# A change to a kernel

A Trainium2 kernel in raw Bass. Each change is traced through the code before it is run; then its result is given, and at the end why.

## The inputs

From the reference program:

~~~python
D_MODEL = 1024
BATCH = 1
SEQ = 512
DEPTH = 1
CHUNK = 64
Q_BLOCK = 128
N_HEADS = 8
HEAD_DIM = 64
ATTN_WIDTH = N_HEADS * 2 * HEAD_DIM
POOL_WINDOWS = (2, 4, 8, 16)
POOL_GROUP = 128
N_POOL_GROUPS = len(POOL_WINDOWS)
POOL_WIDTH = N_POOL_GROUPS * POOL_GROUP
IN_WIDTH = 3 * ATTN_WIDTH + POOL_WIDTH
N_BRANCHES = 2
N_BUCKETS = 32
MAX_DISTANCE = 128
MEM_LEN = 256
X_HEADS = 4
X_HEAD_DIM = D_MODEL // X_HEADS
N_EXPERTS = 32
TOP_K = 4
D_FF = D_MODEL
SWIGLU_ALPHA = 1.702
SWIGLU_LIMIT = 7.0
MOE_BLOCK = 128
EPS = 1e-6
kernel_name = "hybrid_diffattn_pool_moe_chunk_causal"
_drawn_inputs = setup_inputs
def setup_inputs(seed: int = 0) -> dict:
    key = jax.random.key(seed)
    ks = iter(jax.random.split(key, 40))
    L = DEPTH
    f32 = jnp.float32
    def nrm(shape, scale):
        return jax.random.normal(next(ks), shape, f32) * scale
    def gain(shape):
        return 1.0 + nrm(shape, 0.05)
    return {
        "x": nrm((BATCH, SEQ, D_MODEL), 1.0),
        "mem": nrm((BATCH, MEM_LEN, D_MODEL), 1.0),
        "norm_mix_g": gain((L, D_MODEL)),
        "w_in": nrm((L, D_MODEL, IN_WIDTH), D_MODEL ** -0.5),
        "lambda_q1": nrm((L, HEAD_DIM), 0.1),
        "lambda_k1": nrm((L, HEAD_DIM), 0.1),
        "lambda_q2": nrm((L, HEAD_DIM), 0.1),
        "lambda_k2": nrm((L, HEAD_DIM), 0.1),
        "rel_bias": nrm((N_BUCKETS, N_HEADS), 0.5),
        "subln_g": gain((L, 2 * HEAD_DIM)),
        "w_attn_up": nrm((L, ATTN_WIDTH, D_MODEL), ATTN_WIDTH ** -0.5),
        "pool_mix": nrm((L, N_POOL_GROUPS, POOL_GROUP, POOL_GROUP), POOL_GROUP ** -0.5),
        "pool_scale": 1.0 + nrm((L, POOL_WIDTH), 0.1),
        "w_pool_up": nrm((L, POOL_WIDTH, D_MODEL), POOL_WIDTH ** -0.5),
        "w_gate": nrm((L, D_MODEL, N_BRANCHES * D_MODEL), D_MODEL ** -0.5),
        "b_gate": nrm((L, N_BRANCHES * D_MODEL), 0.1),
        "w_out": nrm((L, D_MODEL, D_MODEL), D_MODEL ** -0.5),
        "norm_x_g": gain((L, D_MODEL)),
        "norm_mem_g": gain((L, D_MODEL)),
        "w_xq": nrm((L, D_MODEL, D_MODEL), D_MODEL ** -0.5),
        "w_xkv": nrm((L, D_MODEL, 2 * D_MODEL), D_MODEL ** -0.5),
        "w_xo": nrm((L, D_MODEL, D_MODEL), D_MODEL ** -0.5),
        "norm_ffn_g": gain((L, D_MODEL)),
        "w_router": nrm((L, D_MODEL, N_EXPERTS), D_MODEL ** -0.5),
        "b_router": nrm((L, N_EXPERTS), 0.01),
        "w_gu": nrm((L, N_EXPERTS, D_MODEL, 2 * D_FF), D_MODEL ** -0.5),
        "b_gu": nrm((L, N_EXPERTS, 2 * D_FF), 0.01),
        "w_down": nrm((L, N_EXPERTS, D_FF, D_MODEL), D_FF ** -0.5),
        "b_down": nrm((L, N_EXPERTS, D_MODEL), 0.01),
        "final_norm_g": gain((D_MODEL,)),
    }
def setup_inputs(seed=0):
    import zlib
    import numpy as np
    out = dict(_drawn_inputs(seed))
    spreads = {}
    factors = {'norm_x_g': 4.396, 'b_gu': 8.0, 'b_down': 8.0}
    for name, (base, spread) in spreads.items():
        noise = np.random.default_rng([zlib.crc32(name.encode()), seed]).standard_normal(out[name].shape)
        drawn = base * np.exp(spread * noise) if base else spread * noise
        out[name] = __import__('jax').numpy.asarray(drawn.astype(out[name].dtype))
    for name, factor in factors.items():
        out[name] = (out[name] * factor).astype(out[name].dtype)
    return out
~~~

## The kernel

This version passes the check below. Parts that the changes do not touch are left out, as marked.

~~~python
import math
from contextlib import ExitStack
import concourse.bass as bass
from concourse import mybir
from concourse.alu_op_type import AluOpType as ALU
F32 = mybir.dt.float32
F32R = mybir.dt.float32r
BF16 = mybir.dt.bfloat16
I32 = mybir.dt.int32
U32 = mybir.dt.uint32
ACT = mybir.ActivationFunctionType
AX = mybir.AxisListType
P = 128
D = 1024
KT = D // P
T = 512
TT = T // P
HEADS = 8
HD = 64
WINDOWS = (2, 4, 8, 16)
PAD = 16
CHUNK = 64
MEM = 256
# ... lines 24 to 31 left out
RELW = 640
# ... lines 33 to 35 left out
RING = 4
RAWS = 6
QTS = (0, 3, 1, 2)
UW = 2048
# ... lines 40 to 46 stand in the diff
    def __init__(self, name, c, index, first_unit, units, emptier, order):
        self.name, self.c, self.index = name, c, index
        self.first_unit, self.units = first_unit, units
        self.end_unit = first_unit + units
        self.emptier = emptier
        self.emptied = order + 1
        self.bank = 4 * (index % 2)
# ... lines 54 to 60 stand in the diff
    return chunks, unit
CHUNKS, DENSE_UNITS = plan_chunks()
assert DENSE_UNITS % RING == 0
OF = {name: [c for c in CHUNKS if c.name == name] for name, *_ in GROUPS}
# ... lines 65 to 80 left out
def vec_column(name):
    at = 0
    for n, rows in VEC_ROWS:
        if n == name:
            return at
        at += rows
    raise KeyError(name)
def build(nc, A, out):
    with ExitStack() as ctx:
        def at(name, kb, shape, dt=F32):
            return nc.alloc_sbuf_tensor_at(name, shape, dt, offset=SB0 + int(kb * KB))
# ... lines 92 to 100 left out
        def sem(name):
            return ctx.enter_context(nc.semaphore(name))
# ... lines 103 to 105 left out
        whi = at("whi", 32, [P, RING, UW], F32R)
        wlo = at("wlo", 64, [P, RING, UW], F32R)
        hThi = at("hThi", 96, [P, KT, T], F32R)
        hTlo = at("hTlo", 112, [P, KT, T], F32R)
        mergedhi = at("mergedhi", 96, [P, KT, T], F32R)
        mergedlo = at("mergedlo", 112, [P, KT, T], F32R)
        hxThi = at("hxThi", 96, [P, KT, T], F32R)
# ... lines 113 to 119 stand in the diff
        branch = at("branch", 128, [P, KT, T])
        kT = at("kT", 144, [P, HEADS, T])
        v = at("v", 160, [P, TT, D])
        aThi = at("aThi", 144, [P, HEADS, T], F32R)
        aTlo = at("aTlo", 160, [P, HEADS, T], F32R)
        gate1 = at("gate1", 144, [P, KT, T])
        X = at("X", 160, [P, TT, D])
        kxT = at("kxT", 128, [P, KT, MEM])
        vx = at("vx", 136, [P, MEM // P, D])
        xn = at("xn", 144, [P, TT, D])
        mixT = at("mixT", 176, [P, 4, T])
# ... lines 131 to 134 left out
        wts = at("wts", 196, [P, 2, T])
        wtsT = at("wtsT", 200, [P, 2, 4, P])
# ... lines 137 to 144 stand in the diff
        qxT = at("qxT", 176, [P, KT, T])
        pT = at("pT", 192, [P, 2, 2, T])
# ... lines 147 to 150 left out
        junk_ffn = at("junk_ffn", 192, [P, D])
        gain_ffn = at("gain_ffn", 128, [P, D])
# ... lines 153 to 166 left out
        ident = small("ident", [P, P])
        ones = small("ones", [P, P])
        lower = small("lower", [P, P])
        vecT = small("vecT", [P, 53])
        wr = small("wr", [P, KT, E])
        stat = small("stat", [P, 5, 4])
# ... lines 173 to 176 left out
        newton = small("newton", [P, 2, HEADS * TT])
        gsub = lam4[:, 5:6]
# ... lines 179 to 208 left out
        base = later("base", [P, E])
# ... lines 210 to 233 left out
        poolw = at("poolw", 200, [P, 4, P])
        ps = ctx.enter_context(nc.psum_tensor("ps", [P, 8, 512], F32))
        hf_rows = nc.dram_tensor("hf_rows", [T, D], F32, kind="Internal").ap()
        slot_table = nc.dram_tensor("slot_table", [BLOCKS * CAP, 1], I32, kind="Internal").ap()
        y_rows = nc.dram_tensor("y_rows", [(E + EXTRA) * CAP, D], F32, kind="Internal").ap()
        bias_rows = nc.dram_tensor("bias_rows", [HEADS, P, RELW], F32, kind="Internal").ap()
        raw_landed = [sem(f"raw_landed{i}") for i in range(RAWS)]
        hi_done, lo_done, unit_used = sem("hi_done"), sem("lo_done"), sem("unit_used")
        act_emptied, dve_emptied = sem("act_emptied"), sem("dve_emptied")
        x_in = [sem(f"x_in{t}") for t in range(TT)]
        vecs_in, lam_in, rel_in, first_in, poolw_in, mem_in, x_again, wr_in = (
            sem(n) for n in ("vecs_in", "lam_in", "rel_in", "first_in", "poolw_in", "mem_in", "x_again", "wr_in"))
        gains_in, braw_in = sem("gains_in"), sem("braw_in")
        const_step, const_ready = sem("const_step"), sem("const_ready")
        chain = sem("chain")
        vec_ps, vec_ready = sem("vec_ps"), sem("vec_ready")
        sq_done, norm_ready, turned, turn_hi, turn_lo = (
            sem(n) for n in ("sq_done", "norm_ready", "turned", "turn_hi", "turn_lo"))
# ... lines 252 to 254 left out
        pool_ready, pool_ps, mix_ready, mix_hi, mix_lo = (
            sem(n) for n in ("pool_ready", "pool_ps", "mix_ready", "mix_hi", "mix_lo"))
# ... lines 257 to 259 left out
        a_normed, aT_ps, aT_hi, aT_lo = (sem(n) for n in ("a_normed", "aT_ps", "aT_hi", "aT_lo"))
# ... lines 261 to 263 left out
        bias3_ready, hf_ready, hf_stored, hfT_ps, hfT_ready = (
            sem(n) for n in ("bias3_ready", "hf_ready", "hf_stored", "hfT_ps", "hfT_ready"))
        rl_ps, top_sub, top_exp, chosen_ready, rank_ps, count_ps, dest_ready, ctl_ready = (
            sem(n) for n in ("rl_ps", "top_sub", "top_exp", "chosen_ready", "rank_ps", "count_ps", "dest_ready",
                             "ctl_ready"))
# ... lines 269 to 274 stand in the diff
            sem(n) for n in ("idx_copied", "gathered", "x_turned", "x_hi", "x_ready"))
        sel_gu_ready, sel_dn_ready, gu_biased, dn_biased = (
            sem(n) for n in ("sel_gu_ready", "sel_dn_ready", "gu_biased", "dn_biased"))
        glu_ready, gu_read, sig_ready, t_ready, hid_ready, a_turned, a_hi, a_ready = (
            sem(n) for n in ("glu_ready", "gu_read", "sig_ready", "t_ready", "hid_ready", "a_turned",
# ... lines 280 to 284 left out
        NORM_X, NORM_MEM, NORM_HX, NORM_FFN, NORM_OUT = range(5)
        SQ_BEFORE = {NORM_X: 0, NORM_MEM: TT, NORM_HX: TT + 2, NORM_FFN: 2 * TT + 2}
# ... lines 287 to 290 left out
        UNITS = [(ch, h) for ch in CHUNKS for h in range(ch.units)]
# ... lines 292 to 351 left out
        def _(pool):
# ... lines 353 to 386 left out
            pool.dma_start(y_rows[E * CAP:, :].rearrange("(b s) d -> s b d", s=CAP),
                           zeros[:, :].unsqueeze(1).broadcast_to([P, EXTRA, D])).then_inc(y_zeroed, 16)
            pool.wait_ge(mix_lo, 4)
# ... lines 390 to 396 stand in the diff
                pool.dma_start(braw[E * n:E * n + E, 0:2 * D], A["b_gu"][0]).then_inc(braw_in, 16)
                pool.dma_start(braw[E * n:E * n + E, 2 * D:3 * D], A["b_down"][0]).then_inc(braw_in, 16)
            pool.wait_ge(xo_ps, 2 * XH)
            pool.dma_start(gain_ffn[:, :], A["norm_ffn_g"][0:1, :].broadcast_to([P, D])).then_inc(gains_in, 16)
# ... lines 401 to 479 left out
        def _(act):
            s = nc.scalar
            prepared = [0]
            def prep(u):
                act.wait_ge(raw_landed[u % RING], landed(u))
                if u >= RING:
                    act.wait_ge(unit_used, u - RING + 1)
                s.activation(whi[:, u % RING, :], raw[:, u % RING, :], ACT.Copy).then_inc(hi_done, 1)
            def prep_to(end):
                while prepared[0] < min(end, DENSE_UNITS + RING):
# ... lines 490 to 503 stand in the diff
                if extra:
                    act.wait_ge(*extra)
                for i in range(last):
                    ins = tile(i, ps[:, ch.bank + i, :])
                ins.then_inc(act_emptied, 1)
# ... lines 509 to 513 left out
            for t in range(TT):
                act.wait_ge(x_in[t], 16)
                if t > 0:
                    act.wait_ge(sq_done, t)
                s.activation(junk0[:, :], x_raw[:, t, :], ACT.Square, accum_out=stat[:, NORM_X, t:t + 1]
                             ).then_inc(sq_done, 1)
            prep_to(2)
# ... lines 521 to 527 stand in the diff
            act.wait_ge(biasrep_out, 16)
            for ch in OF["k"]:
                read_chunk(ch, lambda i, b: s.activation(kT[:, 4 * ch.c + i, :], b, ACT.Copy))
            for ch in OF["v"]:
# ... lines 532 to 539 stand in the diff
                    for m in range(2):
                        s.activation(zexp[:, it % 2, m, 0:n], zexp[:, it % 2, m, 0:n], ACT.Exp,
# ... lines 542 to 552 left out
                if 0 <= st < STEPS:
# ... lines 554 to 556 left out
                        act.wait_ge(asq_ready, st)
                    s.activation(asq[:, :], qa[:, h, qt * P:(qt + 1) * P], ACT.Square,
# ... lines 559 to 565 stand in the diff
            for ch in OF["g0"]:
                read_chunk(ch, lambda i, b: s.activation(
                    branch[:, 4 * ch.c + i, :], b, ACT.Sigmoid, bias=vecT[:, bg + 4 * ch.c + i:bg + 4 * ch.c + i + 1]))
# ... lines 569 to 585 stand in the diff
            for ch in OF["xk"]:
                read_chunk(ch, lambda i, b: s.activation(kxT[:, 4 * ch.c + i, :], b[:, 0:MEM], ACT.Copy),
# ... lines 588 to 598 stand in the diff
                for j in range(2):
                    act.wait_ge(xo_ps, 2 * h + j + 1)
                    s.activation(oThi[:, 2 * h + j, :], ps[:, 4 + j, :], ACT.Copy).then_inc(xo_hi, 1)
            for it in range(XH * TT + 1):
# ... lines 603 to 607 left out
                if 0 <= st < XH * TT:
# ... lines 609 to 612 left out
                    s.activation(pT[:, h % 2, :, qt * P:(qt + 1) * P], ps[:, 2 + st % 2, 0:MEM].rearrange(
                        "p (k q) -> p k q", k=2), ACT.Copy).then_inc(xpT_ready, 1)
# ... lines 615 to 631 stand in the diff
                act.wait_ge(raw_landed[m % RAWS], raw_value)
                act.wait_ge(unit_used, used_value)
                s.activation(whi[:, m % RING, :], raws[m % RAWS], ACT.Copy).then_inc(hi_done, 1)
# ... lines 635 to 691 left out
        def _(dve):
# ... lines 693 to 699 left out
            def prep_to(end):
                while prepared[0] < min(end, DENSE_UNITS + RING):
                    u = prepared[0]
                    dve.wait_ge(hi_done, u + 1)
                    v_.tensor_tensor(wlo[:, u % RING, :], raw[:, u % RING, :], whi[:, u % RING, :].bitcast(F32),
                                     ALU.subtract).then_inc(lo_done, 1)
                    prepared[0] += 1
            def rstd(sums, width):
                n = sums.shape[-1]
                y, t = newton[:, 0, 0:n], newton[:, 1, 0:n]
                link(v_.tensor_scalar(sums, sums, 1.0 / width, EPS, ALU.mult, ALU.add))
                link(v_.tensor_scalar(y.bitcast(I32), sums.bitcast(I32), -0.5, float(0x5F3759DF), ALU.mult, ALU.add))
                for _ in range(4):
                    link(v_.scalar_tensor_tensor(out=t, in0=y, scalar=-0.5, in1=y, op0=ALU.mult, op1=ALU.mult))
                    link(v_.tensor_tensor(t, t, sums, ALU.mult))
# ... lines 715 to 735 stand in the diff
                                              ALU.mult, ALU.add, lam4[:, n:n + 1])
            ins.then_inc(lam_dots, 1)
            dve.wait_ge(lam_exp, 1)
            link(v_.tensor_tensor(lam4[:, 4:5], lam4[:, 3:4], lam4[:, 2:3], ALU.subtract))
            link(v_.tensor_scalar(lam4[:, 4:5], lam4[:, 4:5], -LAM_INIT, None, ALU.add))
            prep_to(2)
# ... lines 742 to 748 stand in the diff
            dve.wait_ge(first_in, 16)
            for g, w in enumerate(WINDOWS):
                cur, spare = 0, [1, 2]
                ins = v_.tensor_copy(padded[0][:, PAD:], ps[:, ch.bank + g, :])
# ... lines 753 to 768 left out
                v_.tensor_tensor(mixT[:, g, 0:PAD], tmp[:, PAD:2 * PAD], padded[0][:, PAD:2 * PAD],
                                 ALU.subtract).then_inc(pool_ready, 1)
                dve.wait_ge(pool_ready, g + 1)
            prep_to(OF["v"][-1].end_unit + RING - 2)
# ... lines 773 to 783 stand in the diff
                    dve.wait_ge(logits_ps, it + 1)
                    dve.wait_ge(bias_masked, h + 1)
                    for m in range(2):
                        v_.tensor_tensor_reduce(zexp[:, b, m, 0:n], ps[:, 2 * b + m, 0:n], relbias[:, h % 2, T - n:T],
                                                1.0, -3e38, ALU.add, ALU.max, att[:, b, m:m + 1]).then_inc(z_ready, 1)
# ... lines 789 to 809 left out
            for h in range(HEADS):
                o = qa[:, h, :].rearrange("p (q d) -> p q d", q=TT)
                v_.tensor_tensor(o, o, ssa[:, h * TT:(h + 1) * TT].unsqueeze(2).broadcast_to([P, TT, P]),
# ... lines 813 to 819 stand in the diff
                dve.wait_ge(mix_hi, i + 1)
                v_.tensor_tensor(mixlo[:, i, :], mixT[:, i, :], mixhi[:, i, :].bitcast(F32),
                                 ALU.subtract).then_inc(mix_lo, 1)
            prep_to(OF["g0"][-1].end_unit + RING)
            for ch in OF["ya"]:
                dve.wait_ge(act_emptied, OF["g0"][ch.c].emptied)
                dve.wait_ge(unit_used, ch.end_unit)
                for i in range(4):
                    c = branch[:, 4 * ch.c + i, :]
                    ins = v_.tensor_tensor(c, ps[:, ch.bank + i, :], c, ALU.mult)
# ... lines 830 to 837 stand in the diff
                dve.wait_ge(unit_used, ch.end_unit)
                for i in range(4):
                    c = gate1[:, 4 * ch.c + i, :]
                    ins = v_.tensor_tensor(c, ps[:, ch.bank + i, :], c, ALU.mult)
                ins.then_inc(dve_emptied, 1)
                dve.wait_ge(dve_emptied, ch.emptied)
                prep_to(ch.end_unit + RING)
# ... lines 845 to 866 stand in the diff
                    dve.wait_ge(xo_hi, 2 * h + j + 1)
                    v_.tensor_tensor(oTlo[:, 2 * h + j, :], ps[:, 4 + j, :], oThi[:, 2 * h + j, :].bitcast(F32),
                                     ALU.subtract).then_inc(xo_lo, 1)
# ... lines 870 to 886 left out
            link(v_.tensor_tensor(braw[:, :], braw[:, :], btmp[:, :], ALU.subtract))
            link(v_.tensor_copy(btmp[:, :], braw[:, :]))
# ... lines 889 to 907 stand in the diff
            for t in range(TT):
                link(v_.max(top8[:, t, :], logit[:, t, :]))
            for t in range(TT):
                ins = v_.max_index(topi[:, t, :], top8[:, t, :], logit[:, t, :])
# ... lines 912 to 944 left out
            link(v_.tensor_tensor(own[:, :], upto[:, 16:], own[:, :], ALU.subtract))
            link(v_.scalar_tensor_tensor(out=base[:, :], in0=own[:, :], scalar=float(CAP), in1=over_base[:, :],
# ... lines 947 to 952 stand in the diff
                                     ALU.is_equal, ALU.mult).then_inc(first_sel_ready, 1)
# ... lines 954 to 1044 left out
        def _(pe):
            t_ = nc.tensor
            def split_product(dst, first, second, start, stop):
                t_.matmul(dst, first[0], second[0], start=start, stop=False)
                t_.matmul(dst, first[0], second[1], start=False, stop=False)
                return t_.matmul(dst, first[1], second[0], start=False, stop=stop)
            def free_banks(ch):
                if ch.index >= 2:
                    old = CHUNKS[ch.index - 2]
                    pe.wait_ge(act_emptied if old.emptier == "act" else dve_emptied, old.emptied)
            def dense(ch, act_hi, act_lo, feature_major, ready=None, n=T, tiles=4):
                free_banks(ch)
                kts = 4 * ch.units
# ... lines 1058 to 1064 stand in the diff
                        for i in range(tiles):
                            if feature_major:
                                col = kk * 512 + i * P
                                first = (whi[:, u % RING, col:col + P], wlo[:, u % RING, col:col + P])
                                second = (act_hi[:, k, 0:n], act_lo[:, k, 0:n])
                                dst = ps[:, ch.bank + i, 0:n]
                            else:
                                first = (act_hi[:, k, i * P:(i + 1) * P], act_lo[:, k, i * P:(i + 1) * P])
                                second = (whi[:, u % RING, kk * 512:kk * 512 + 512],
                                          wlo[:, u % RING, kk * 512:kk * 512 + 512])
# ... lines 1075 to 1092 stand in the diff
            dense(OF["q"][1], hThi, hTlo, True)
            for ch in OF["k"]:
                dense(ch, hThi, hTlo, True)
            for ch in OF["v"]:
# ... lines 1097 to 1105 stand in the diff
                h, qt = st // TT, QTS[st % TT]
                n = P * (qt + 1)
                if st >= 2:
                    pe.wait_ge(z_ready, 2 * (st - 1))
                for m in range(2):
                    mm = t_.matmul(ps[:, 2 * (st % 2) + m, 0:n], qa[m * HD:(m + 1) * HD, h, qt * P:(qt + 1) * P],
# ... lines 1112 to 1114 left out
            for it in range(STEPS + 2):
# ... lines 1116 to 1127 left out
                if 0 <= st < STEPS:
# ... lines 1129 to 1133 left out
                    for kb in range(qt + 1):
                        mm = t_.matmul(ps[:, 6 + st % 2, 0:P], wtsT[:, st % 2, kb, :], v[:, kb, h * P:(h + 1) * P],
                                       start=kb == 0, stop=kb == qt)
                    mm.then_inc(av_ps, 1)
            pe.wait_ge(av_read, STEPS)
# ... lines 1139 to 1169 stand in the diff
                if st >= 2:
                    pe.wait_ge(xexp, st - 1)
                for j in range(2):
                    mm = t_.matmul(ps[:, st % 2, 0:MEM], qxT[:, 2 * h + j, qt * P:(qt + 1) * P], kxT[:, 2 * h + j, :],
# ... lines 1174 to 1176 left out
            for it in range(XH * TT + 2):
# ... lines 1178 to 1189 left out
                if st >= 0 and st % TT == TT - 1:
                    h = st // TT
                    pe.wait_ge(xpT_ready, st + 1)
                    for j in range(2):
                        if h >= 1:
                            pe.wait_ge(xo_lo, 2 * (h - 1) + j + 1)
                        for kb in range(MEM // P):
                            c = h * MEM + j * P
                            mm = t_.matmul(ps[:, 4 + j, :], vx[:, kb, c:c + P], pT[:, h % 2, kb, :], start=kb == 0,
# ... lines 1199 to 1213 stand in the diff
                for k in range(KT):
                    mm = t_.matmul(ps[:, 0, t * E:(t + 1) * E], hfT[:, k, t * P:(t + 1) * P], wr[:, k, :],
                                   start=k == 0, stop=k == KT - 1)
            mm.then_inc(rl_ps, 1)
            pe.wait_ge(chosen_ready, 1)
            for t in range(TT):
                mm = t_.matmul(ps[:, 2, 0:E], ones[:, :], chosen[:, t, :], start=t == 0, stop=t == TT - 1)
# ... lines 1221 to 1323 left out
~~~

## The check

Each version is built for the chip and then run in the instruction-level simulator with its race detector on. The run must end, and the outputs must be finite and agree with the reference within bounds. A version can fail by a data race, a semaphore race, a deadlock, NaN or inf, wrong values, a read of memory that it has not written, or a refusal by the build. The simulator fills memory that was never written with NaN and refuses most reads of bytes that still belong to an earlier tile.

## Change 1, to the kernel above

~~~diff
--- before.py
+++ after.py
@@ -40,7 +40,9 @@
 KB = 1024
 SB0 = 16512
 GROUPS = [("u", 1, 2, "dve"), ("q", 2, 2, "act"), ("k", 2, 2, "act"), ("v", 2, 2, "act"),
-          ("g0", 2, 2, "act"), ("ya", 2, 2, "dve"), ("g1", 2, 2, "act"), ("yb", 2, 1, "dve"),
+          ("pm", 1, 0, "dve"),
+          ("g0", 2, 2, "act"), ("ya", 2, 2, "dve"), ("g1", 1, 2, "act"), ("mt", 1, 0, "dve"),
+          ("g1", 1, 2, "act"), ("yb", 2, 1, "dve"),
           ("xk", 2, 2, "act"), ("xv", 2, 2, "act"), ("out", 2, 2, "dve"), ("xq", 2, 2, "act"),
           ("xo", 2, 2, "dve")]
 class Chunk:
@@ -54,7 +56,8 @@
 def plan_chunks():
     chunks, unit, emptied = [], 0, {"act": 0, "dve": 0}
     for name, n, units, emptier in GROUPS:
-        for c in range(n):
+        for _ in range(n):
+            c = sum(ch.name == name for ch in chunks)
             chunks.append(Chunk(name, c, len(chunks), unit, units, emptier, emptied[emptier]))
             unit += units
             emptied[emptier] += 1
@@ -113,7 +116,8 @@
         hxTlo = at("hxTlo", 112, [P, KT, T], F32R)
         oThi = at("oThi", 96, [P, KT, T], F32R)
         oTlo = at("oTlo", 112, [P, KT, T], F32R)
-        hf = at("hf", 96, [P, TT, D])
+        hfa, hfb = at("hfa", 136, [P, 2, D]), at("hfb", 96, [P, 2, D])
+        hf_tile = [hfa[:, 0, :], hfa[:, 1, :], hfb[:, 0, :], hfb[:, 1, :]]
         hfT = at("hfT", 112, [P, KT, T])
         x_raw = at("x_raw", 128, [P, TT, D])
         qa = at("qa", 128, [P, HEADS, T])
@@ -137,8 +141,8 @@
         mixhi = at("mixhi", 184, [P, 4, T], F32R)
         mixlo = at("mixlo", 192, [P, 4, T], F32R)
         mem_raw = at("mem_raw", 176, [P, MEM // P, D])
-        mThi = at("mThi", 184, [P, KT, MEM], F32R)
-        mTlo = at("mTlo", 192, [P, KT, MEM], F32R)
+        mThi = at("mThi", 160, [P, KT, MEM], F32R)
+        mTlo = at("mTlo", 168, [P, KT, MEM], F32R)
         zeros = at("zeros", 200, [P, D])
         junk_mem = at("junk_mem", 200, [P, D])
         junk_x = at("junk_x", 200, [P, D])
@@ -269,6 +273,7 @@
         table_zeroed, table_filled, table_in, table_f_ready, slots_ps, slots_ready = (
             sem(n) for n in ("table_zeroed", "table_filled", "table_in", "table_f_ready", "slots_ps", "slots_ready"))
         late_const = sem("late_const")
+        out_first, xo_first = sem("out_first"), sem("xo_first")
         first_sel_ready, first_ps, first_ready = sem("first_sel_ready"), sem("first_ps"), sem("first_ready")
         zeros_ready, y_zeroed = sem("zeros_ready"), sem("y_zeroed")
         idx_copied, gathered, x_turned, x_hi, x_ready = (
@@ -390,7 +395,7 @@
             pool.wait_ge(mix_hi, 4)
             for t in range(MEM // P):
                 pool.dma_start(mem_raw[:, t, :], A["mem"][0, t * P:(t + 1) * P, :]).then_inc(mem_in, 16)
-            pool.wait_ge(unit_used, OF["ya"][-1].end_unit)
+            pool.wait_ge(unit_used, OF["xv"][-1].end_unit)
             pool.dma_start(X[:, :, :], A["x"][0].rearrange("(t p) d -> p t d", p=P)).then_inc(x_again, 16)
             pool.wait_ge(turned, 3 * KT)
             for n in range(3):
@@ -490,14 +495,14 @@
                     prep(prepared[0])
                     prepared[0] += 1
             def squares(which, tiles, src, junk):
-                for t in range(tiles):
+                for t in tiles:
                     if t > 0:
                         act.wait_ge(sq_done, SQ_BEFORE[which] + t)
                     s.activation(junk, src(t), ACT.Square, accum_out=stat[:, which, t:t + 1]).then_inc(sq_done, 1)
-            def turn_evac(turn, hi, gcol, n):
+            def turn_evac(turn, base, hi, gcol):
                 for k in range(KT):
                     act.wait_ge(turned, KT * turn + k + 1)
-                    s.activation(hi[:, k, :], ps[:, k, 0:n], ACT.Copy, scale=vecT[:, gcol + k:gcol + k + 1]
+                    s.activation(hi[:, k, :], ps[:, (base + k) % 8, :], ACT.Copy, scale=vecT[:, gcol + k:gcol + k + 1]
                                  ).then_inc(turn_hi, 1)
             def read_chunk(ch, tile, last=4, extra=None, held_back=0):
                 act.wait_ge(unit_used, ch.end_unit)
@@ -521,7 +526,7 @@
             act.wait_ge(lam_dots, 1)
             s.activation(lam4[:, 2:4], lam4[:, 0:2], ACT.Exp).then_inc(lam_exp, 1)
             act.wait_ge(vec_ready, 1)
-            turn_evac(0, hThi, vec_column("norm_mix_g"), T)
+            turn_evac(0, OF["u"][0].bank, hThi, vec_column("norm_mix_g"))
             prep_to(OF["u"][0].end_unit + RING)
             for ch in OF["q"]:
                 read_chunk(ch, lambda i, b: s.activation(qa[:, 4 * ch.c + i, :], b, ACT.Copy, scale=HD ** -0.5))
@@ -532,8 +537,8 @@
                 read_chunk(ch, lambda i, b: s.activation(v[:, i, ch.c * 512:ch.c * 512 + 512], b, ACT.Copy),
                            held_back=2 * ch.c)
             for it in range(STEPS + 4):
-                if it == 8:
-                    prep_to(OF["v"][-1].end_unit + RING)
+                if it in (5, 13):
+                    prep_to(OF["v"][-1].end_unit + RING - (it == 5))
                 if it < STEPS:
                     n = P * (QTS[it % TT] + 1)
                     act.wait_ge(neg_ready, it + 1)
@@ -559,7 +564,7 @@
                                  accum_out=ssa[:, TT * h + qt:TT * h + qt + 1]).then_inc(asq_ready, 1)
             for h in range(HEADS):
                 act.wait_ge(aT_ps, h + 1)
-                s.activation(aThi[:, h, :], ps[:, h, :], ACT.Copy, scale=gsub).then_inc(aT_hi, 1)
+                s.activation(aThi[:, h, :], ps[:, (OF["g0"][0].bank + h) % 8, :], ACT.Copy, scale=gsub).then_inc(aT_hi, 1)
             for i in range(4):
                 s.activation(mixhi[:, i, :], mixT[:, i, :], ACT.Copy).then_inc(mix_hi, 1)
             bg = vec_column("b_gate")
@@ -569,17 +574,23 @@
             for ch in OF["ya"]:
                 act.wait_ge(dve_emptied, ch.emptied)
                 prep_to(ch.end_unit + RING)
-            for ch in OF["g1"]:
+            act.wait_ge(mem_in, 16 * (MEM // P))
+            act.wait_ge(y_zeroed, 16)
+            squares(NORM_MEM, range(MEM // P), lambda t: mem_raw[:, t, :], junk_mem[:, :])
+            def gate1_evac(ch):
                 read_chunk(ch, lambda i, b: s.activation(
                     gate1[:, 4 * ch.c + i, :], b, ACT.Sigmoid,
                     bias=vecT[:, bg + 8 + 4 * ch.c + i:bg + 8 + 4 * ch.c + i + 1]))
-            act.wait_ge(mem_in, 16 * (MEM // P))
-            act.wait_ge(y_zeroed, 16)
-            squares(NORM_MEM, MEM // P, lambda t: mem_raw[:, t, :], junk_mem[:, :])
+            gate1_evac(OF["g1"][0])
+            mg = vec_column("norm_mem_g")
+            for k in range(KT):
+                act.wait_ge(turned, KT + k // 2 * 2 + 2)
+                s.activation(mThi[:, k, :], ps[:, OF["mt"][0].bank + k // 2, k % 2 * MEM:(k % 2 + 1) * MEM], ACT.Copy,
+                             scale=vecT[:, mg + k:mg + k + 1]).then_inc(turn_hi, 1)
+            gate1_evac(OF["g1"][1])
             for ch in OF["yb"]:
                 act.wait_ge(dve_emptied, ch.emptied)
                 prep_to(ch.end_unit + RING)
-            turn_evac(1, mThi, vec_column("norm_mem_g"), MEM)
             for k in range(KT):
                 act.wait_ge(merged_f, k + 1)
                 s.activation(mergedhi[:, k, :], branch[:, k, :], ACT.Copy).then_inc(merged_h, 1)
@@ -588,11 +599,13 @@
                            extra=(merged_l, KT))
             for ch in OF["xv"]:
                 read_chunk(ch, lambda i, b: s.activation(vx[:, i, ch.c * 512:ch.c * 512 + 512], b, ACT.Copy), last=2)
-            for ch in OF["out"]:
-                act.wait_ge(dve_emptied, ch.emptied)
-                prep_to(ch.end_unit + RING)
-            squares(NORM_HX, TT, lambda t: X[:, t, :], junk_x[:, :])
-            turn_evac(2, hxThi, vec_column("norm_x_g"), T)
+            for half in range(2):
+                act.wait_ge(dve_emptied, OF["out"][half].emptied)
+                squares(NORM_HX, (2 * half, 2 * half + 1), lambda t: X[:, t, :], junk_x[:, :])
+                if half == 0:
+                    prep_to(OF["out"][-1].end_unit + RING - 1)
+            turn_evac(2, OF["xq"][0].bank, hxThi, vec_column("norm_x_g"))
+            prep_to(OF["out"][-1].end_unit + RING)
             for ch in OF["xq"]:
                 read_chunk(ch, lambda i, b: s.activation(qxT[:, 4 * ch.c + i, :], b, ACT.Copy, scale=MEM ** -0.5))
             def cross_out(h):
@@ -615,17 +628,19 @@
                 if st % TT == TT - 1 and st >= TT:
                     cross_out(st // TT - 1)
             cross_out(XH - 1)
-            for ch in OF["xo"]:
-                act.wait_ge(dve_emptied, ch.emptied)
-                prep_to(ch.end_unit + RING)
             act.wait_ge(bias3_ready, 1)
-            squares(NORM_FFN, TT, lambda t: X[:, t, :], junk_ffn[:, :])
+            for half in range(2):
+                act.wait_ge(dve_emptied, OF["xo"][half].emptied)
+                squares(NORM_FFN, (2 * half, 2 * half + 1), lambda t: X[:, t, :], junk_ffn[:, :])
+                if half == 0:
+                    prep_to(DENSE_UNITS + RING - 1)
             for t in range(TT):
                 act.wait_ge(hf_ready, t + 1)
-                act.dma_start(hf_rows[t * P:(t + 1) * P, :], hf[:, t, :]).then_inc(hf_stored, 16)
+                act.dma_start(hf_rows[t * P:(t + 1) * P, :], hf_tile[t]).then_inc(hf_stored, 16)
             for k in range(KT):
                 act.wait_ge(hfT_ps, k + 1)
-                s.activation(hfT[:, k, :], ps[:, k, :], ACT.Copy).then_inc(hfT_ready, 1)
+                s.activation(hfT[:, k, :], ps[:, (OF["xo"][0].bank + k) % 8, :], ACT.Copy).then_inc(hfT_ready, 1)
+            prep_to(DENSE_UNITS + RING)
             act.wait_ge(top_sub, 1)
             s.activation(gatew[:, :], gatew[:, :], ACT.Exp).then_inc(top_exp, 1)
             def hi(m, raw_value, used_value):
@@ -715,21 +730,21 @@
                     link(v_.scalar_tensor_tensor(out=y, in0=t, scalar=1.5, in1=y, op0=ALU.add, op1=ALU.mult))
                 link(v_.tensor_copy(sums, y))
             def norm(which, tiles, dst, src):
-                dve.wait_ge(sq_done, SQ_BEFORE[which] + tiles)
-                rstd(stat[:, which, 0:tiles], D)
-                for t in range(tiles):
+                dve.wait_ge(sq_done, SQ_BEFORE[which] + tiles[-1] + 1)
+                rstd(stat[:, which, tiles[0]:tiles[-1] + 1], D)
+                for t in tiles:
                     v_.tensor_scalar(dst(t), src(t), stat[:, which, t:t + 1], None, ALU.mult).then_inc(norm_ready, 1)
-            def turn_evac(turn, hi, lo, gcol, n):
+            def turn_evac(turn, base, hi, lo, gcol):
                 for k in range(KT):
                     dve.wait_ge(turn_hi, KT * turn + k + 1)
-                    v_.scalar_tensor_tensor(out=lo[:, k, :], in0=ps[:, k, 0:n], scalar=vecT[:, gcol + k:gcol + k + 1],
+                    v_.scalar_tensor_tensor(out=lo[:, k, :], in0=ps[:, (base + k) % 8, :], scalar=vecT[:, gcol + k:gcol + k + 1],
                                             in1=hi[:, k, :].bitcast(F32), op0=ALU.mult, op1=ALU.subtract
                                             ).then_inc(turn_lo, 1)
             dve.wait_ge(vec_ps, 1)
             link(v_.tensor_copy(vecT[:, :], ps[:, 6, 0:53]))
             sub = vec_column("subln_g")
             v_.tensor_scalar(gsub, vecT[:, sub:sub + 1], 1.0 - LAM_INIT, None, ALU.mult).then_inc(vec_ready, 1)
-            norm(NORM_X, TT, lambda t: x_raw[:, t, :], lambda t: x_raw[:, t, :])
+            norm(NORM_X, range(TT), lambda t: x_raw[:, t, :], lambda t: x_raw[:, t, :])
             dve.wait_ge(lam_in, 64)
             for n in range(2):
                 ins = v_.tensor_tensor_reduce(lamjunk[:, n, :], lamrow[:, 2 * n, :], lamrow[:, 2 * n + 1, :], 1.0, 0.0,
@@ -742,7 +757,7 @@
             for i in range(3):
                 ins = v_.memset(padded[i][:, 0:PAD], 0.0)
             link(ins)
-            turn_evac(0, hThi, hTlo, vec_column("norm_mix_g"), T)
+            turn_evac(0, OF["u"][0].bank, hThi, hTlo, vec_column("norm_mix_g"))
             prep_to(OF["u"][0].end_unit + RING)
             ch = OF["u"][0]
             dve.wait_ge(unit_used, ch.end_unit)
@@ -773,11 +788,13 @@
             pcol = vec_column("pool_scale")
             for g in range(4):
                 dve.wait_ge(pool_ps, g + 1)
-                v_.tensor_scalar(mixT[:, g, :], ps[:, OF["v"][0].bank + g, :], vecT[:, pcol + g:pcol + g + 1], None,
+                v_.tensor_scalar(mixT[:, g, :], ps[:, OF["pm"][0].bank + g, :], vecT[:, pcol + g:pcol + g + 1], None,
                                  ALU.mult).then_inc(mix_ready, 1)
+            dve.wait_ge(mix_ready, 4)
+            v_.memset(newton[:, 0, 0:1], 0.0).then_inc(dve_emptied, 1)
             for it in range(STEPS + 3):
-                if it == 8:
-                    prep_to(OF["v"][-1].end_unit + RING)
+                if it in (5, 13):
+                    prep_to(OF["v"][-1].end_unit + RING - (it == 5))
                 if it < STEPS:
                     h, qt, b = it // TT, QTS[it % TT], it % 2
                     n = P * (qt + 1)
@@ -813,7 +830,7 @@
                                  ALU.mult).then_inc(a_normed, 1)
             for h in range(HEADS):
                 dve.wait_ge(aT_hi, h + 1)
-                v_.scalar_tensor_tensor(out=aTlo[:, h, :], in0=ps[:, h, :], scalar=gsub,
+                v_.scalar_tensor_tensor(out=aTlo[:, h, :], in0=ps[:, (OF["g0"][0].bank + h) % 8, :], scalar=gsub,
                                         in1=aThi[:, h, :].bitcast(F32), op0=ALU.mult, op1=ALU.subtract
                                         ).then_inc(aT_lo, 1)
             for i in range(4):
@@ -830,8 +847,15 @@
                 ins.then_inc(dve_emptied, 1)
                 prep_to(ch.end_unit + RING)
             dve.wait_ge(dve_emptied, OF["ya"][-1].emptied)
+            norm(NORM_MEM, range(MEM // P), lambda t: mem_raw[:, t, :], lambda t: mem_raw[:, t, :])
             prep_to(OF["g1"][0].end_unit + RING)
-            norm(NORM_MEM, MEM // P, lambda t: mem_raw[:, t, :], lambda t: mem_raw[:, t, :])
+            mg = vec_column("norm_mem_g")
+            for k in range(KT):
+                dve.wait_ge(turn_hi, KT + k // 2 * 2 + 2)
+                ins = v_.scalar_tensor_tensor(
+                    out=mTlo[:, k, :], in0=ps[:, OF["mt"][0].bank + k // 2, k % 2 * MEM:(k % 2 + 1) * MEM],
+                    scalar=vecT[:, mg + k:mg + k + 1], in1=mThi[:, k, :].bitcast(F32), op0=ALU.mult, op1=ALU.subtract)
+            ins.then_inc(dve_emptied, 1)
             prep_to(OF["g1"][-1].end_unit + RING)
             for ch in OF["yb"]:
                 dve.wait_ge(act_emptied, OF["g1"][ch.c].emptied)
@@ -845,22 +869,28 @@
                 for i in range(4):
                     k = 4 * ch.c + i
                     v_.tensor_tensor(branch[:, k, :], branch[:, k, :], gate1[:, k, :], ALU.add).then_inc(merged_f, 1)
-            turn_evac(1, mThi, mTlo, vec_column("norm_mem_g"), MEM)
             for k in range(KT):
                 dve.wait_ge(merged_h, k + 1)
                 v_.tensor_tensor(mergedlo[:, k, :], branch[:, k, :], mergedhi[:, k, :].bitcast(F32),
                                  ALU.subtract).then_inc(merged_l, 1)
             prep_to(OF["xv"][-1].end_unit + RING)
             dve.wait_ge(x_again, 16)
-            for ch in OF["out"]:
-                dve.wait_ge(unit_used, ch.end_unit)
-                for i in range(4):
-                    c = X[:, i, ch.c * 512:ch.c * 512 + 512]
-                    ins = v_.tensor_tensor(c, ps[:, ch.bank + i, :], c, ALU.add)
+            def residual(half, ch, first_done, count):
+                if half == 0:
+                    dve.wait_ge(first_done, count)
+                else:
+                    dve.wait_ge(unit_used, ch.end_unit)
+                for i in range(2):
+                    x = X[:, 2 * half + i, :]
+                    ins = v_.tensor_tensor(x, ps[:, ch.bank + 2 * i:ch.bank + 2 * i + 2, :].rearrange(
+                        "p b n -> p (b n)"), x, ALU.add)
                 ins.then_inc(dve_emptied, 1)
-                prep_to(ch.end_unit + RING)
-            norm(NORM_HX, TT, lambda t: xn[:, t, :], lambda t: X[:, t, :])
-            turn_evac(2, hxThi, hxTlo, vec_column("norm_x_g"), T)
+            for half in range(2):
+                residual(half, OF["out"][half], out_first, 1)
+                norm(NORM_HX, (2 * half, 2 * half + 1), lambda t: xn[:, t, :], lambda t: X[:, t, :])
+                if half == 0:
+                    prep_to(OF["out"][-1].end_unit + RING - 1)
+            turn_evac(2, OF["xq"][0].bank, hxThi, hxTlo, vec_column("norm_x_g"))
             prep_to(OF["xq"][-1].end_unit + RING)
             def cross_out(h):
                 for j in range(2):
@@ -889,19 +919,17 @@
             v_.tensor_copy(bias3[E:2 * E, :], btmp[E:2 * E, :])
             link(v_.tensor_tensor(braw[:, :], braw[:, :], btmp[:, :], ALU.subtract))
             v_.tensor_copy(bias3[2 * E:3 * E, :], braw[2 * E:3 * E, :]).then_inc(bias3_ready, 1)
-            for ch in OF["xo"]:
-                dve.wait_ge(unit_used, ch.end_unit)
-                for i in range(4):
-                    c = X[:, i, ch.c * 512:ch.c * 512 + 512]
-                    ins = v_.tensor_tensor(c, ps[:, ch.bank + i, :], c, ALU.add)
-                ins.then_inc(dve_emptied, 1)
-                prep_to(ch.end_unit + RING)
             dve.wait_ge(gains_in, 48)
-            dve.wait_ge(sq_done, SQ_BEFORE[NORM_FFN] + TT)
-            rstd(stat[:, NORM_FFN, :], D)
-            for t in range(TT):
-                v_.scalar_tensor_tensor(out=hf[:, t, :], in0=X[:, t, :], scalar=stat[:, NORM_FFN, t:t + 1], in1=gain_ffn[:, :], op0=ALU.mult,
-                                        op1=ALU.mult).then_inc(hf_ready, 1)
+            for half in range(2):
+                residual(half, OF["xo"][half], xo_first, 1)
+                dve.wait_ge(sq_done, SQ_BEFORE[NORM_FFN] + 2 * half + 2)
+                rstd(stat[:, NORM_FFN, 2 * half:2 * half + 2], D)
+                for t in (2 * half, 2 * half + 1):
+                    v_.scalar_tensor_tensor(out=hf_tile[t], in0=X[:, t, :], scalar=stat[:, NORM_FFN, t:t + 1],
+                                            in1=gain_ffn[:, :], op0=ALU.mult, op1=ALU.mult).then_inc(hf_ready, 1)
+                if half == 0:
+                    prep_to(DENSE_UNITS + RING - 1)
+            prep_to(DENSE_UNITS + RING)
             dve.wait_ge(rl_ps, 1)
             link(v_.tensor_tensor(logit[:, :, :], ps[:, 0, 0:TT * E].rearrange("p (t e) -> p t e", t=TT),
                                   brt[:, :].unsqueeze(1).broadcast_to([P, TT, E]), ALU.add))
@@ -947,6 +975,7 @@
                                          op0=ALU.mult, op1=ALU.add))
             dve.wait_ge(rank_ps, 1)
             link(v_.tensor_copy(rank[:, :, :], ps[:, 1, 0:TT * E].rearrange("p (t e) -> p t e", t=TT)))
+            dve.wait_ge(hf_stored, 16 * TT)
             for e in range(2):
                 for t in range(TT):
                     v_.tensor_scalar(first_sel[:, e, t, :], iota_s[:, :], rank[:, t, e:e + 1], chosen[:, t, e:e + 1],
@@ -1058,7 +1087,7 @@
                 for half in range(ch.units):
                     u = ch.first_unit + half
                     if ready:
-                        pe.wait_ge(ready[0], ready[1][half if ch.bank == 0 else 1])
+                        pe.wait_ge(ready[0], ready[1][half])
                     pe.wait_ge(lo_done, u + 1)
                     for kk in range(4):
                         k = 4 * half + kk
@@ -1075,18 +1104,43 @@
                                 dst = ps[:, ch.bank + i, :]
                             mm = split_product(dst, first, second, k == 0, k == kts - 1)
                     mm.then_inc(unit_used, 1)
-            def turn(which, tiles, src, before):
-                for t in range(tiles):
-                    pe.wait_ge(norm_ready, before + t + 1)
-                    for k in range(KT):
-                        tr = t_.transpose(ps[:, k, t * P:(t + 1) * P], src[:, t, k * P:(k + 1) * P], ident[:, :])
-                        if t == tiles - 1:
-                            tr.then_inc(turned, 1)
+            def dense_by_tokens(chunks, act_hi, act_lo, first_done):
+                for half, ch in enumerate(chunks):
+                    free_banks(ch)
+                    for c in range(2):
+                        for j in range(2):
+                            u = chunks[c].first_unit + j
+                            if half == 0:
+                                pe.wait_ge(lo_done, u + 1)
+                            for kk in range(4):
+                                k = 4 * j + kk
+                                for i in range(2):
+                                    tok_ = slice((2 * half + i) * P, (2 * half + i + 1) * P)
+                                    mm = split_product(
+                                        ps[:, ch.bank + 2 * i + c, :], (act_hi[:, k, tok_], act_lo[:, k, tok_]),
+                                        (whi[:, u % RING, kk * 512:kk * 512 + 512],
+                                         wlo[:, u % RING, kk * 512:kk * 512 + 512]), k == 0, k == KT - 1)
+                            if half == 1:
+                                mm.then_inc(unit_used, 1)
+                    if half == 0:
+                        mm.then_inc(first_done, 1)
+            def turn(base, src, ready, before, done, second=None):
+                for pair in range(2):
+                    for k0 in (0, KT // 2):
+                        if pair == 0 and k0 and second is not None:
+                            pe.wait_ge(*second)
+                        for t in (2 * pair, 2 * pair + 1):
+                            pe.wait_ge(ready, before + t + 1)
+                            for k in range(k0, k0 + KT // 2):
+                                tr = t_.transpose(ps[:, (base + k) % 8, t * P:(t + 1) * P],
+                                                  src[t][:, k * P:(k + 1) * P], ident[:, :])
+                                if t == TT - 1:
+                                    tr.then_inc(done, 1)
             pe.wait_ge(const_ready, 2)
             pe.wait_ge(vecs_in, 16 * len(VEC_ROWS))
             t_.transpose(ps[:, 6, 0:53], vecs[:, :], ident[0:53, 0:53]).then_inc(vec_ps, 1)
             pe.wait_ge(vec_ready, 1)
-            turn(0, TT, x_raw, 0)
+            turn(OF["u"][0].bank, [x_raw[:, t, :] for t in range(TT)], norm_ready, 0, turned)
             halves = (KT // 2, KT)
             dense(OF["u"][0], hThi, hTlo, True, (turn_lo, halves))
             dense(OF["q"][0], hThi, hTlo, True)
@@ -1097,9 +1151,9 @@
                 dense(ch, hThi, hTlo, False)
             pe.wait_ge(poolw_in, 16)
             pe.wait_ge(pool_ready, 4)
-            pe.wait_ge(act_emptied, OF["v"][0].emptied)
+            free_banks(OF["pm"][0])
             for g in range(4):
-                t_.matmul(ps[:, OF["v"][0].bank + g, :], poolw[:, g, :], mixT[:, g, :], start=True, stop=True
+                t_.matmul(ps[:, OF["pm"][0].bank + g, :], poolw[:, g, :], mixT[:, g, :], start=True, stop=True
                           ).then_inc(pool_ps, 1)
             pe.wait_ge(act_emptied, OF["v"][-1].emptied)
             def logits(st):
@@ -1139,31 +1193,37 @@
             for h in range(HEADS):
                 pe.wait_ge(a_normed, h + 1)
                 for q in range(TT):
-                    tr = t_.transpose(ps[:, h, q * P:(q + 1) * P], qa[:, h, q * P:(q + 1) * P], ident[:, :])
+                    tr = t_.transpose(ps[:, (OF["g0"][0].bank + h) % 8, q * P:(q + 1) * P], qa[:, h, q * P:(q + 1) * P], ident[:, :])
                 tr.then_inc(aT_ps, 1)
-            pe.wait_ge(aT_lo, HEADS)
             for ch in OF["g0"]:
+                pe.wait_ge(aT_lo, 4 * (ch.c + 1))
                 dense(ch, hThi, hTlo, True)
             for ch in OF["ya"]:
                 dense(ch, aThi, aTlo, True)
-            for ch in OF["g1"]:
-                dense(ch, hThi, hTlo, True)
+            dense(OF["g1"][0], hThi, hTlo, True)
+            mt = OF["mt"][0]
+            free_banks(mt)
+            for t in range(MEM // P):
+                pe.wait_ge(norm_ready, TT + t + 1)
+                for k in range(KT):
+                    tr = t_.transpose(ps[:, mt.bank + k // 2, k % 2 * MEM + t * P:k % 2 * MEM + (t + 1) * P],
+                                      mem_raw[:, t, k * P:(k + 1) * P], ident[:, :])
+                    if t == MEM // P - 1:
+                        tr.then_inc(turned, 1)
+            dense(OF["g1"][1], hThi, hTlo, True)
             pe.wait_ge(mix_lo, 4)
             for ch in OF["yb"]:
                 dense(ch, mixhi, mixlo, True)
-            pe.wait_ge(dve_emptied, OF["yb"][-1].emptied)
-            turn(1, MEM // P, mem_raw, TT)
             for ch in OF["xk"]:
-                dense(ch, mThi, mTlo, True, (turn_lo, (KT + KT // 2, 2 * KT)), n=MEM)
+                dense(ch, mThi, mTlo, True, n=MEM)
             for ch in OF["xv"]:
                 dense(ch, mThi, mTlo, False, tiles=MEM // P)
             pe.wait_ge(merged_l, KT)
-            for ch in OF["out"]:
-                dense(ch, mergedhi, mergedlo, False)
-            pe.wait_ge(dve_emptied, OF["out"][-1].emptied)
-            turn(2, TT, xn, TT + MEM // P)
+            dense_by_tokens(OF["out"], mergedhi, mergedlo, out_first)
+            pe.wait_ge(dve_emptied, OF["out"][0].emptied)
+            turn(OF["xq"][0].bank, [xn[:, t, :] for t in range(TT)], norm_ready, TT + MEM // P, turned, (dve_emptied, OF["out"][1].emptied))
             for ch in OF["xq"]:
-                dense(ch, hxThi, hxTlo, True, (turn_lo, (2 * KT + KT // 2, 3 * KT)))
+                dense(ch, hxThi, hxTlo, True, (turn_lo, (KT + KT // 2, 2 * KT)))
             pe.wait_ge(act_emptied, OF["xq"][-1].emptied)
             def cross_logits(st):
                 h, qt = st // TT, st % TT
@@ -1199,15 +1259,9 @@
                                            stop=kb == 1)
                         mm.then_inc(xo_ps, 1)
             pe.wait_ge(xo_lo, 2 * XH)
-            for ch in OF["xo"]:
-                dense(ch, oThi, oTlo, False)
-            pe.wait_ge(dve_emptied, OF["xo"][-1].emptied)
-            for t in range(TT):
-                pe.wait_ge(hf_ready, t + 1)
-                for k in range(KT):
-                    tr = t_.transpose(ps[:, k, t * P:(t + 1) * P], hf[:, t, k * P:(k + 1) * P], ident[:, :])
-                    if t == TT - 1:
-                        tr.then_inc(hfT_ps, 1)
+            dense_by_tokens(OF["xo"], oThi, oTlo, xo_first)
+            pe.wait_ge(dve_emptied, OF["xo"][0].emptied)
+            turn(OF["xo"][0].bank, hf_tile, hf_ready, 0, hfT_ps, (dve_emptied, OF["xo"][1].emptied))
             pe.wait_ge(hfT_ready, KT)
             pe.wait_ge(wr_in, 16)
             for t in range(TT):
~~~

### Trace

1. The diff in order.
   - GROUPS gains `pm` and `mt`, splits `g1`, and numbers `c` by name.
   - `hf` becomes `hfa` (136–144 KB) and `hfb` (96–104).
   - `mThi`/`mTlo` move to 160–176, and there are two new semaphores, `out_first` and `xo_first`.
   - The pool's X load waits for xv's end.
   - ACT: `squares` takes a list, `turn_evac` takes a base bank, prep moves to steps 5 and 13, the mem norm and transpose move up, and out/xo go by halves.
   - DVE mirrors this, with a memset of `newton` that counts `pm` and a wait on `hf_stored`.
   - PE: `ready` is indexed by `half`; `dense_by_tokens` and a new `turn` appear; waits change.

2. Plan. Indices and banks:
   - u 0/b0, q 1/b4 2/b0, k 3/b4 4/b0, v 5/b4 6/b0, pm 7/b4
   - g0 8/b0 9/b4, ya 10/b0 11/b4, g1_0 12/b0, mt 13/b4, g1_1 14/b0
   - yb 15/b4 16/b0, xk 17/b4 18/b0, xv 19/b4 20/b0
   - out 21/b4 22/b0, xq 23/b4 24/b0, xo 25/b4 26/b0

   Unit ends are v 14, g0 18, ya 22, g1 24 and 26, yb 28, xk 32, xv 36, out 40, xq 44, xo 48. The total of 48 divides by 4. Zero-unit chunks add nothing to UNITS. `emptied` on DVE is u 1, pm 2, ya 3 and 4, mt 5, yb 6 and 7, out 8 and 9, xo 10 and 11.

3. Are there as many `dve_emptied` increments as the plan counts? `pm` gets one from the memset after `mix_ready` 4, `mt` one from its last subtract, out and xo one per `residual`. DVE issues them in plan order. The memset's bytes are next written in `rstd`, whose first linked instruction comes between them. Counts agree.

4. `pm`: `free_banks` waits for v0, as the removed line did, and bank 4 equals v0's old bank. g0_0 (b0) waits for v1; g0_1 (b4) waits for `dve_emptied` 2. The aT transposes use banks 0 to 7. `aT_lo` 4 means ACT and DVE have left banks 0–3, which g0_0 writes; `aT_lo` 8 frees 4–7 for g0_1. Branch overlays `qa`, but g0's matmuls follow all transposes on PE, and the Trainium skill's TensorE page has matmuls completing in order. Clean.

5. Prep at step 5: `prep_to(17)` makes unit 16, needing `unit_used` 13; step 13 makes unit 17, needing 14. PE has finished v by then. ACT and DVE agree on both ends. The loader's lines are left out.

6. `mt`. Waits: `free_banks` needs ya1 (4), then `norm_ready` 5 and 6. DVE reaches `norm(NORM_MEM...)` right after ya, and ACT's squares come before `gate1_evac`, so no cycle forms. Transposes for t=1 raise `turned` 9 to 16. ACT for k=0,1 waits 10, k=6,7 waits 16: a bank's two halves are both written before it is read. DVE waits `turn_hi` 10 to 16, both halves read. No bank is shared at once.

7. Who owns 160–176 when mThi is written? aTlo, last read by ya's matmuls, which precede the transposes on PE. mTlo follows through `turn_hi`. Does xk see complete mTlo, since its `ready` went away? yb0 is index 15 and waits `dve_emptied` 5, the last mTlo write; xk follows on PE. X's DMA waits `unit_used` 36, after xv's last read of mT. junk_mem still follows `y_zeroed`.

8. Weight ring across g1 and yb: ACT preps to 26 after ya, to 28 after g1_0 (`unit_used` 24), to 30 after g1_1. DVE's `prep_to(28)` stands before the mt evacuation and waits for ACT's, which depends only on g1_0. g1_0's units 22 and 23 were ready. This closes without a cycle.

9. `dense_by_tokens` for out. All of units 36–39 must be in the ring at once: slots 0–3, prepared with `prep_to(40)` after xv. Half 0 writes banks 4–7 at `bank+2i+c`, tokens i, columns c; `residual` reads two adjacent banks as 1024 columns into X tile `2*half+i`. Layout matches. Half 0 raises only `out_first`; half 1 raises `unit_used` 37 to 40 in unit order. DVE and ACT `prep_to(43)` need `unit_used` up to 39, which PE's half 1 gives without waiting for them. Then residual 1 waits 40. No deadlock.

10. Norm by halves. ACT squares wait `dve_emptied` 8, then 9; sq_done goes 7, 8, then 9, 10; DVE waits 6+2 and 6+4. This also orders DVE's re-read of its own X. `rstd` on two columns touches other bytes than ACT's next accumulators.

11. Turn for xq, base 4. k 0–3 go to banks 4–7 after out0 is emptied; k 4–7 to banks 0–3 after `dve_emptied` 9, placed before the first such write. `turned` 17–24 fires in k order on t=3. ACT and DVE wait 16+k+1. `turn_lo` now skips mt, so it stands at 8, and PE waits 12 and 16: after 12, banks 4–7 are free and k 0–3 ready, which is xq0's half 0. For xq1 all 16 have been waited. hxThi overlays merged data whose readers ended before the transposes.

12. xo and hf. Unit 47 is prepared by `prep_to(48)`. PE waits `xo_lo` 8, covering banks 4 and 5; banks 0–3 were read by ACT before `xpT_ready` 16. hfa overlays vx, whose last reads precede `xo_first`. hfb overlays oThi while half 1 reads it? DVE writes tiles 2, 3 only after residual 1, which waits `unit_used` 48. hfT overlays oTlo after all its reads. junk_ffn overlays pT, read before `xo_first`. The `gains_in` 48 wait moved up; gain_ffn's DMA needs only `xo_ps` 8. The senders of the other 32 are left out.

13. FFN turn: waits 10 and 11, `hfT_ps` 1–8, ACT reads `(4+k)%8`. `prep_to(51)` needs `unit_used` 47, and `prep_to(52)` on DVE waits for ACT after the hfT copies, which need only hf_ready. Later tiles over 136–144: first_sel gets a wait on all four stores, 64; the addresses of the others are left out. Bank 0 for the router waits `hfT_ready` 8.

14. Operands: DVE takes at most one PSUM input in each changed instruction, and its output is written to SBUF. New names `tok_`, `hf_tile`, `mg` are assigned before use.

15. No fault follows from the printed lines. The riskiest new access is hfb's write over oThi during the token-split product, closed by `dve.wait_ge(unit_used, ch.end_unit)` in `residual`. What stays open is only unprinted, such as the loader, what overlays hfa, and who sends the gains. A pass is forecast.

Verdict before the run: it passes the check (chance of passing: 80 in 100).

### Result

The version passed the check.

## Why change 1 passed

A near version failed with a data race:

~~~text
RaceCondition: Single-core race (core 0)
WRITE(hf_62) without proper synchronization with prior op READ(oThi_60) which is PE instruction #2582, but this WRITE is only synchronized with PE instructions through #2533.
Prior Instruction I-6466 :  PE Matmult out=[dt.float32@ps_set+512:[[4096, 128], [1, 512]]] in=[dt.float32r@whi_52_set+4096:[[8192, 128], [1, 512]], dt.float32r@oThi_60_set+256:[[4096, 128], [1, 128]]] start_tensor_calc=True stop_tensor_calc=False tile_size=(128, 128) tile_position=(0, 0) 
[cut]
~~~

From that version to this one (the hunks that bear on the fault; 6 others are left out):

~~~diff
--- before.py
+++ after.py
@@ -117,5 +117,6 @@
         oThi = at("oThi", 96, [P, KT, T], F32R)
         oTlo = at("oTlo", 112, [P, KT, T], F32R)
-        hf = at("hf", 96, [P, TT, D])
+        hfa, hfb = at("hfa", 136, [P, 2, D]), at("hfb", 96, [P, 2, D])
+        hf_tile = [hfa[:, 0, :], hfa[:, 1, :], hfb[:, 0, :], hfb[:, 1, :]]
         hfT = at("hfT", 112, [P, KT, T])
         x_raw = at("x_raw", 128, [P, TT, D])
@@ -925,5 +926,5 @@
                 rstd(stat[:, NORM_FFN, 2 * half:2 * half + 2], D)
                 for t in (2 * half, 2 * half + 1):
-                    v_.scalar_tensor_tensor(out=hf[:, t, :], in0=X[:, t, :], scalar=stat[:, NORM_FFN, t:t + 1],
+                    v_.scalar_tensor_tensor(out=hf_tile[t], in0=X[:, t, :], scalar=stat[:, NORM_FFN, t:t + 1],
                                             in1=gain_ffn[:, :], op0=ALU.mult, op1=ALU.mult).then_inc(hf_ready, 1)
                 if half == 0:
~~~

The place most likely to break is `hf` lying over `oThi` (both at 96 KB) once the work goes by token halves. In `dense_by_tokens`, half 1 still reads all of `oThi` for tokens 256 to 511 while DVE, released by `xo_first`, already writes normalised tiles 0 and 1.

The near version kept `hf` at 96. Tile 0 covered the first 4 KB, which is `oThi` k 0 and 1. Its message shows this. The read is `oThi` +256 (k 0, token 256) into `ps`+512 (bank 1), with `whi` +4096 (slot 2, unit 46). That is xo's half 1, c=1, k=0. Counting 48 matmuls per c puts it 49th in half 1. #2533 is 49 before #2582, so it is likely the last matmul of half 0, the one that raises `xo_first`.

Here `hfa` at 136 takes tiles 0 and 1. It lies over `vx`, whose last PE reads come before `xo_first`. `hfb` at 96 takes only tiles 2 and 3, written after `residual(1, ...)` has passed `dve.wait_ge(unit_used, ch.end_unit)` with 48.

The kernel before the change had `hf` at 96 safely, because DVE waited for both xo chunks before any `hf` write. The rule comes from the message: a write must be ordered after the prior reads of its bytes.

The trace in hindsight. The forecast was right. Step 12 decided it: it set `hfa` over `vx`, asked whether `hfb` meets half 1's reads of `oThi`, and closed that with `unit_used` 48. Step 15 named the same access as the riskiest. Step 8 relies on `read_chunk` preparing units at its end, lines left out. Step 5 left the loader open, step 12 the senders of the other 32 of `gains_in`, and step 13 the later tiles over 136 to 144 KB. The pass settles these doubts for the simulator only; the chip was not run.

To carry over. When a product is split into halves and the next stage starts after the first half, check whether that stage's output overlays an operand that the second half still reads in full, and which wait each output tile stands behind.
